# A change to a kernel

A Trainium2 kernel in raw Bass for eight cores. Each change is traced through the code before it is run; then its result is given, and at the end why.

## The inputs

From the reference program:

~~~python
D_MODEL = 1024
BATCH = 8
SEQ = 2048
DEPTH = 1
N_MEM = 256
D_MIX = D_MODEL
D_HGRN = D_MIX // 2
D_POOL = D_MIX - D_HGRN
HGRN_HEADS = 4
HGRN_HEAD_DIM = D_HGRN // HGRN_HEADS
CHUNK = 64
POOL_WINDOWS = (2, 4, 8, 16)
POOL_GROUPS = len(POOL_WINDOWS)
POOL_GROUP_DIM = D_POOL // POOL_GROUPS
D_IN_PROJ = 4 * D_HGRN + D_POOL
D_FF = ((8 * D_MODEL // 3 + 255) // 256) * 256
XA_HEADS = 4
XA_HEAD_DIM = D_MODEL // XA_HEADS
ALPHA = (2.0 * DEPTH) ** 0.25
BETA = (8.0 * DEPTH) ** -0.25
LN_EPS = 1e-5
RMS_EPS = 1e-6
def setup_inputs(seed: int = 0) -> dict:
    key = jax.random.key(seed)
    ks = jax.random.split(key, 26)
    L = DEPTH
    nrm = lambda k, shape, scale: jax.random.normal(k, shape, jnp.float32) * scale
    return {
        "x": nrm(ks[0], (BATCH, SEQ, D_MODEL), 1.0),
        "mem": nrm(ks[1], (BATCH, N_MEM, D_MODEL), 1.0),
        "w_ffn1_in": nrm(ks[2], (L, D_MODEL, 2 * D_FF), D_MODEL ** -0.5),
        "w_ffn1_out": nrm(ks[3], (L, D_FF, D_MODEL), BETA * D_FF ** -0.5),
        "ln1_g": 1.0 + nrm(ks[4], (L, D_MODEL), 0.02),
        "ln1_b": nrm(ks[5], (L, D_MODEL), 0.02),
        "w_mix_in": nrm(ks[6], (L, D_MODEL, D_IN_PROJ), D_MODEL ** -0.5),
        "hgrn_lb": nrm(ks[7], (L + 1, D_HGRN), 0.5),
        "hgrn_gnorm": 1.0 + nrm(ks[8], (L, HGRN_HEAD_DIM), 0.02),
        "pool_w": nrm(ks[9], (L, POOL_GROUPS, POOL_GROUP_DIM, POOL_GROUP_DIM), POOL_GROUP_DIM ** -0.5),
        "pool_scale": 1.0 + nrm(ks[10], (L, D_POOL), 0.1),
        "w_mix_out": nrm(ks[11], (L, D_MIX, D_MODEL), BETA * D_MIX ** -0.5),
        "ln2_g": 1.0 + nrm(ks[12], (L, D_MODEL), 0.02),
        "ln2_b": nrm(ks[13], (L, D_MODEL), 0.02),
        "xa_wq": nrm(ks[14], (L, D_MODEL, D_MODEL), D_MODEL ** -0.5),
        "xa_wk": nrm(ks[15], (L, D_MODEL, D_MODEL), D_MODEL ** -0.5),
        "xa_wv": nrm(ks[16], (L, D_MODEL, D_MODEL), BETA * D_MODEL ** -0.5),
        "xa_wo": nrm(ks[17], (L, D_MODEL, D_MODEL), BETA * D_MODEL ** -0.5),
        "ln3_g": 1.0 + nrm(ks[18], (L, D_MODEL), 0.02),
        "ln3_b": nrm(ks[19], (L, D_MODEL), 0.02),
        "w_ffn2_in": nrm(ks[20], (L, D_MODEL, 2 * D_FF), D_MODEL ** -0.5),
        "w_ffn2_out": nrm(ks[21], (L, D_FF, D_MODEL), BETA * D_FF ** -0.5),
        "ln4_g": 1.0 + nrm(ks[22], (L, D_MODEL), 0.02),
        "ln4_b": nrm(ks[23], (L, D_MODEL), 0.02),
    }
~~~

## The kernel

This version passes the check below. Parts that the changes do not touch are left out, as marked.

~~~python
from contextlib import ExitStack
import numpy as np
import concourse.bass as bass
import concourse.mybir as mybir
from concourse.bass_utils import run_bass_kernel_spmd
F32 = mybir.dt.float32
BF16 = mybir.dt.bfloat16
I32 = mybir.dt.int32
AF = mybir.ActivationFunctionType
ALU = mybir.AluOpType
AX = mybir.AxisListType
D = 1024
KC = 8
DFF = 2816
JC = 22
NMEM = 256
ALPHA = 2.0 ** 0.25
# ... lines 18 to 24 left out
S = 2048
NT = S // 128
TG = 512
F1 = 12.0
HT = 228.4
STEP = 3.46
YT = 4.75
# ... lines 32 to 34 left out
M0 = F1 + 2 * HT - PACE["lead"]
# ... lines 36 to 46 left out
HT2 = 40 * STEP2 + 16 * YT
MIX = dict(sc=-3.688, mask=-1.008, pm=1.775, add=3.666, mul=0.982, sb=7.196, o=4.872, osq=6.569, ostd=6.688, osg=2.552,
# ... lines 49 to 52 left out
LN = dict(mom=0.285, var=1.827, std=1.7, cen=3.588, nrm=6.78, nb=8.565, store=8.235, tr=11.686)
def t_ffn(f, half, s):
    if f == 0:
        return F1 + HT * half + (STEP * s if half or s > 3 else (-5.0, -2.4, 11.0, 11.8)[s])
    if half:
        return F2 + HT2 + STEP * s
    return F2 + FX[s] if s < 4 else F2 + STEP2 * (s - 4)
def t_y(g, nh):
    if g < 16 or g >= 48:
        f, i = (0, g) if g < 16 else (1, g - 48)
        return t_ffn(f, i // 8, 44) + (2 * (i % 8) + nh) * YT
    if g < 32:
        return t_tile(g - 16) + MIX["out"] + 1.8 * nh
    return t_a(g - 32) + ATT["out"] + 1.8 * nh
def t_res(g, nh):
    return t_y(g, nh) + (4.8 if g < 16 or g >= 48 else 1.75)
# ... lines 69 to 74 left out
SEQ = sorted(range(64), key=lambda g: t_y(g, 0))
AT = {g: n for n, g in enumerate(SEQ)}
def t_x(tt):
    if tt < 8:
        return (0.0, 1.0, 5.0, 6.0, 9.2, 9.6, 15.2, 15.6)[tt]
    return F1 + 105.0 + 7.0 * (tt - 8)
FIRST = ((0, 0, 2.5), (0, 1, 7.0), (1, 0, 8.0), (1, 1, 10.0), (2, 0, 15.0), (3, 0, 17.0), (2, 1, 23.0), (3, 1, 24.0))
def step(f, half, s):
    if (f, half) == (1, 0) and s < 8:
        return s % 4, s // 4
    return 2 * (s // 4) + s % 2, s // 2 % 2
def hslot(f, j):
    if f == 0 or j >= 12:
        return j
    return j + 8 if j < 4 else j - 4
def last_use(f, half, j):
    return max(s for s in range(44) if step(f, half, s)[0] == j)
PROJ_AT = dict(f=(0.922, 8.689, 8.227, 7.889), i=(13.675, 22.59, 23.323, 20.219), q=(33.534, 31.608, 34.035, 34.056),
               g=(25.598, 43.601, 44.871, 53.435), v=(45.622, 47.826, 42.212, 53.869))
PROJ = sorted([(kind, j, off) for kind, offs in PROJ_AT.items() for j, off in enumerate(offs)], key=lambda t: t[2])
MIXW = dict(tanh=2.283, log=12.566, log_h=-2.629, cum=16.346, cum_h=0.151, exp=22.126, exp_h=1.446, nexp=22.057, kd=19.87,
            kd_h=4.419, gl=17.547, g=25.861, kt=24.626, kt_h=12.333, qd=-0.33)
T_Q = [off for kind, j, off in PROJ if kind == "q"]
PREP = [("mt", ti) for ti in range(2)]
for kind1, kind2 in (("kt", "k2"), ("vt", "v2")):
    for hp in range(2):
        PREP += [(kind1, hp, dc) for dc in range(4)]
# ... lines 102 to 108 stand in the diff
        k = next(gen, None)
        if k is not None:
            heads.append((k, i, gen))
    while heads:
        head = min(heads, key=lambda t: t[:2])
        heads.remove(head)
        k = next(head[2], None)
        if k is not None:
            heads.append((k, head[1], head[2]))
def bank_table():
    plan = []
    for tt in range(NT):
        plan.append((t_x(tt), 4 + tt % 2, ("x", tt)))
    for f in range(2):
        for half in range(2):
            for s in range(44):
                plan.append((t_ffn(f, half, s), s % 2, ("gate", f, half, s)))
                plan.append((t_ffn(f, half, s) + STEP / 2, 2 + s % 2, ("up", f, half, s)))
    for g in range(64):
        for nh in range(2):
            plan.append((t_y(g, nh), 6 + nh, ("y", g, nh)))
    for p in range(len(PREP)):
        plan.append((t_prep(p), 4 + p % 2, ("prep", p)))
    for u in range(4):
        for n, (kind, j, off) in enumerate(PROJ):
            plan.append((t_w(u) + off, n % 2, (kind, u, j)))
    for i in range(NT):
        b = t_tile(i)
        plan.append((b + MIX["sc"], PB["sc"], ("sc", i)))
        if i < NT - 1:
            plan.append((b + MIX["pm"], PB["pm"], ("pm", i)))
        plan.append((b + MIX["o"], PB["o"], ("o", i)))
        plan.append((b + MIX["pool"], PB["pool"], ("pool", i)))
    for i in range(NT):
        for hp in range(2):
            plan.append((t_a(i) + 1.75 * hp, PB["as1" if i < 8 else "as2"] + hp, ("as", i, hp)))
    count = [0] * 8
    table = {}
    for slot, bank, key in sorted(plan):
        table[key] = (bank, count[bank])
        count[bank] += 1
    return table
def build():
    nc = bass.Bass("TRN2", target_bir_lowering=False)
    def din(name, shape):
        return nc.dram_tensor(name, list(shape), F32, kind="ExternalInput").ap()
    x_d = din("x", [S, D])
    mem_d = din("mem", [NMEM, D])
    wf_in_d = [din("wf1_in", [JC, 128, KC * 256]), din("wf2_in", [JC, 128, KC * 256])]
    wf_out_d = [din("wf1_out", [128, JC * D]), din("wf2_out", [128, JC * D])]
# ... lines 159 to 164 left out
    wo_d = din("wo", [2, 128, 4 * D])
# ... lines 166 to 169 left out
    out_d = nc.dram_tensor("out", [S, D], F32, kind="ExternalOutput").ap()
# ... lines 171 to 176 left out
    with st:
        AW = 53200
        arena = st.enter_context(nc.sbuf_tensor("arena", [128, AW], F32))
        psb = [st.enter_context(nc.psum_tensor(f"ps{i}", [128, 512], F32))[:] for i in range(8)]
        sems = {}
        def sem(name):
            if name not in sems:
                sems[name] = st.enter_context(nc.semaphore(name))
            return sems[name]
        class Alloc:
            def __init__(self, base, end):
                self.off = base
                self.end = end
            def view(self, words, dt, shape):
                v = arena[:, self.off:self.off + words]
                if dt is not F32:
                    v = v.bitcast(dt)
                self.off += words
                assert self.off <= self.end, f"region overflow {self.off} {self.end}"
                if len(shape) == 2:
                    return v.rearrange("p (a b) -> p a b", a=shape[0])
                if len(shape) == 3:
                    return v.rearrange("p (a b c) -> p a b c", a=shape[0], b=shape[1])
                return v
            def f32(self, *shape):
                return self.view(int(np.prod(shape)), F32, shape)
            def bf16(self, *shape):
                return self.view(int(np.prod(shape)) // 2, BF16, shape)
        A = Alloc(0, AW)
        XT = A.bf16(KC, S)
        identB = A.bf16(128)
        zt = [A.f32(D) for _ in range(4)]
        nb = [A.bf16(D) for _ in range(2)]
        gain = A.f32(D)
        shift = A.f32(D)
        stat = [A.f32(4) for _ in range(4)]
# ... lines 213 to 218 stand in the diff
        lbt = A.f32(4)
        fsc = A.f32(4)
        fbi = A.f32(4)
        nfac = A.f32(4)
        scanmask = A.bf16(TG)
        P_WI = A.off
        P_SG = P_WI + 4096
        P_H = P_SG + 1024
        P_WO = P_H + 11264
        P_S = P_WO + 11264
        P_END = P_S + 9728
        assert P_END <= AW, P_END
        A = Alloc(P_WI, P_S)
        wi = [A.bf16(KC, 256) for _ in range(4)]
        sg = [A.f32(TG), A.f32(TG)]
        H = A.bf16(JC, 1024)
        wo = A.bf16(JC, D)
        A = Alloc(P_S, P_END)
# ... lines 237 to 240 left out
        A = Alloc(A.off - 2048, P_END)
        xb = [A.bf16(D) for _ in range(8)]
        A = Alloc(P_S, P_S + 4096)
        identF = A.f32(128)
        iotf = A.f32(128)
        ioti = arena[:, A.off:A.off + 128].bitcast(I32)
        A.off += 128
# ... lines 248 to 251 left out
        bstage = arena[:, A.off:A.off + 1152]
# ... lines 253 to 257 left out
        A = Alloc(P_END - 2048, P_END)
# ... lines 259 to 261 left out
        A = Alloc(P_WI, P_H)
# ... lines 263 to 265 left out
        A = Alloc(P_H, P_S)
# ... lines 267 to 269 left out
        P_E = A.off
        E = A.f32(4, TG)
        P_Q = A.off
        qd = [A.bf16(4, TG), qd1]
        P_K = A.off
        kd0 = A.bf16(4, TG)
        assert A.off == P_WO
# ... lines 277 to 281 left out
        bands = arena[:, A.off:A.off + 1152]
# ... lines 283 to 292 left out
        G = A.f32(4, NT)
        A = Alloc(P_S, P_END)
# ... lines 295 to 298 left out
        A = Alloc(P_S, P_END)
        K2 = A.bf16(KC, D)
        V2 = A.bf16(KC, D)
        A = Alloc(P_E, P_WO)
# ... lines 303 to 306 left out
        A = Alloc(P_WO + 18 * 512, P_S)
# ... lines 308 to 319 left out
        def ps(key):
            return psb[BANK[key][0]]
        def full(key):
            return sem(f"ps{BANK[key][0]}_full")
        def free(key):
            return sem(f"ps{BANK[key][0]}_free")
        def before(key):
            return BANK[key][1]
        def after(key):
            return BANK[key][1] + 1
        def bank_free(e, key):
            if before(key):
                e.wait_ge(free(key), before(key))
        def mm_chain(e, out, pairs):
            n = len(pairs)
            ins = None
            for i, (l, r) in enumerate(pairs):
                ins = e.matmul(out, l, r, start=(i == 0), stop=(i == n - 1))
            return ins
        def transposes(e, key, tiles):
            v = ps(key).bitcast(BF16)
            ins = None
            for n, src in enumerate(tiles):
# ... lines 343 to 346 left out
        def ln_gain_pool(e):
            for l, name in ((0, "0"), (1, "1"), (2, "2a"), (2, "2b"), (3, "3")):
                if name == "0":
                    yield F1 + 70.0
                    e.wait_ge(full(("up", 0, 0, 18)), after(("up", 0, 0, 18)))
# ... lines 352 to 354 left out
                else:
                    last = {"1": 15, "2b": 31, "3": 47}[name]
                    yield t_res(last, 1) + 9.0 if l < 3 else t_ffn(1, 0, 30)
                    e.wait_ge(sem("ln_out"), AT[last] + 1)
# ... lines 359 to 367 left out
        def z_load(e, n):
            g = SEQ[n]
            rows = slice((g % 16) * 128, (g % 16) * 128 + 128)
            return e.dma_start(out=zt[n % 4], in_=(x_d if g < 16 else res_d)[rows, :])
        def ln_load_sp(e):
            for n in range(64):
                g = SEQ[n]
                if n < 4:
                    if n % 2 == 0:
                        yield -100.0 + 1.5 * n
                        if n == 2:
                            e.wait_ge(sem("z_load0"), 16)
                        z_load(e, n).then_inc(sem(f"z_load{n % 4}"), 16)
                    continue
                yield max(t_y(g, 0) - 14.0, t_res(SEQ[n - 4], 1) + 6.3)
                e.wait_ge(sem(f"z_store{n % 4}"), 16 * (n // 4))
                nb_done(e, n - 4)
                z_load(e, n).then_inc(sem(f"z_load{n % 4}"), 16)
        def ln_load_act(e):
            for n in (1, 3):
                yield -101.5 + 1.5 * n
                if n == 3:
                    e.wait_ge(sem("z_load1"), 16)
                z_load(e, n).then_inc(sem(f"z_load{n % 4}"), 16)
# ... lines 392 to 399 stand in the diff
                for nh in range(2):
                    yield t_res(g, nh)
# ... lines 402 to 407 stand in the diff
            for nh in range(2):
                e.wait_ge(free(("y", g, nh)), after(("y", g, nh)))
        def nb_free(e, n):
            if n >= 2:
                xt_done(e, SEQ[n - 2])
# ... lines 413 to 418 stand in the diff
                        e.wait_ge(sem("ln_var"), n - 1)
# ... lines 420 to 429 stand in the diff
                s = stat[n % 4]
                e.wait_ge(sem("ln_var"), n + 1)
                e.tensor_scalar(s[:, 2:3], s[:, 1:2], LN_EPS, None, ALU.add).then_inc(sem("ln_st"), 1)
                e.wait_ge(sem("ln_st"), n + 1)
                e.tensor_tensor(s[:, 3:4], s[:, 2:3], mhalf[:, 0:1], ALU.pow).then_inc(sem("ln_rstd"), 1)
        def ln_norm_dve(e):
            for n, g in enumerate(SEQ):
                z = zt[n % 4]
                s = stat[n % 4]
                l = g // 16
                g_by, s_by, name = norm_of(g)
# ... lines 441 to 446 stand in the diff
                e.wait_ge(sem("ln_cen"), n + 1)
                e.wait_ge(sem(f"ln_shift{name}"), 16)
                e.scalar_tensor_tensor(z, z, s[:, 3:4], s_by, ALU.mult, ALU.add).then_inc(sem("ln_out"), 1)
                if l < 2:
                    yield r + LN["nb"]
                    e.wait_ge(sem("ln_out"), n + 1)
                    nb_free(e, n)
                    e.tensor_copy(nb[n % 2], z).then_inc(sem("ln_nb"), 1)
        def ln_nb_pool(e):
            for n, g in enumerate(SEQ):
                if g // 16 == 2:
                    yield t_res(g, 1) + LN["nb"]
                    e.wait_ge(sem("ln_out"), n + 1)
                    nb_free(e, n)
                    e.tensor_copy(nb[n % 2], zt[n % 4]).then_inc(sem("ln_nb_pool"), 1)
        def ln_tr_sp(e):
            for n, g in enumerate(SEQ):
                if g >= 48:
                    continue
                yield t_res(g, 1) + LN["tr"]
                nb_done(e, n)
                t0 = (g % 16) * 128
                e.dma_start_transpose(out=XT[:, :, t0:t0 + 128], in_=nb[n % 2]).then_inc(sem(f"xt{n % 2}"), 16)
        def xt_done(e, g):
            e.wait_ge(sem(f"xt{AT[g] % 2}"), 16 * (AT[g] // 2 + 1))
        def x_load_pool(e):
            for tt in range(4, NT):
# ... lines 474 to 477 left out
        def x_cast_dve(e):
            for tt in range(4):
                yield t_x(tt) - 0.5 - tt % 2
                e.wait_ge(sem(f"z_load{tt}"), 16)
                e.tensor_copy(xb[tt], zt[tt]).then_inc(sem("x_cast"), 1)
        def x_tr_pe(e):
            for tt in range(NT):
# ... lines 485 to 492 left out
                bank_free(e, key)
                transposes(e, key, [xb[tt % 8][:, c * 128:(c + 1) * 128] for c in range(KC)]).then_inc(full(key), 1)
        def x_xt_act(e):
            for tt in range(NT):
                if tt in (0, 1, 2, 3, 4, 6):
                    continue
# ... lines 499 to 501 left out
                e.activation(XT[:, :, tt * 128:(tt + 1) * 128], bank_bf16(key, KC), AF.Identity).then_inc(free(key), 1)
        def x_xt_dve(e):
            for tt in (0, 1, 2, 3, 4, 6):
                yield t_x(tt) + 1.0
                key = ("x", tt)
                e.wait_ge(full(key), after(key))
                e.tensor_copy(XT[:, :, tt * 128:(tt + 1) * 128], bank_bf16(key, KC)).then_inc(free(key), 1)
        def ffn_a_pe(e, f):
            for half in range(2):
                for s in range(4 if (f, half) == (0, 0) else 0, 44):
                    j, tg = step(f, half, s)
                    ld = half * JC + j
                    w = wi[ld % 4]
                    t0 = half * 1024 + tg * TG
                    yield t_ffn(f, half, s)
                    if s in (0, 4 if (f, half) == (1, 0) else 2):
                        for t in range(t0 // 128, t0 // 128 + 4):
                            if f == 0:
# ... lines 520 to 526 stand in the diff
                    mm_chain(e, ps(key), [(w[:, k, 0:128], XT[:, k, tok]) for k in range(KC)]).then_inc(full(key), 1)
                    yield t_ffn(f, half, s) + STEP / 2
                    key = ("up", f, half, s)
                    bank_free(e, key)
# ... lines 531 to 537 stand in the diff
                    key = (part, 0, 0, s)
# ... lines 539 to 545 stand in the diff
                                   [(wi[j][:, k, n * 128:(n + 1) * 128], XT[:, k, t0:t0 + 256]) for k in range(KC)])
                    if c:
                        ins.then_inc(full(key), 1)
        def ffn_silu_act(e, f):
            for half in range(2):
                for s in range(44):
                    yield t_ffn(f, half, s) + 1.9
                    n = half * 44 + s
                    key = ("gate", f, half, s)
                    e.wait_ge(full(key), after(key))
                    if n >= 2:
                        old = ("up", f, (n - 2) // 44, (n - 2) % 44)
                        e.wait_ge(free(old), after(old))
                    if f == 0 or half:
                        e.activation(sg[n % 2], ps(key), AF.Silu).then_inc(free(key), 1)
                    else:
                        if n == 0:
                            e.wait_ge(sem("m_qd"), 16)
                        e.activation(sg[n % 2], ps(key), AF.Tanh, scale=0.5).then_inc(sem("f_th"), 1)
        def ffn_h_dve(e, f):
            for half in range(2):
                for s in range(44):
                    yield t_ffn(f, half, s) + 3.7
                    n = half * 44 + s
                    j, tg = step(f, half, s)
                    gk, uk = ("gate", f, half, s), ("up", f, half, s)
                    factor = 0.5
                    if f == 1 and half == 0:
                        e.wait_ge(sem("f_th"), n + 1)
                        e.scalar_tensor_tensor(sg[n % 2], sg[n % 2], 1.0, ps(gk), ALU.add, ALU.mult).then_inc(free(gk), 1)
                        factor = 0.25
                    e.wait_ge(free(gk), after(gk))
                    e.wait_ge(full(uk), after(uk))
                    if half:
                        last = ("y", 48 * f + 7, 1)
                        e.wait_ge(full(last), after(last))
                    e.scalar_tensor_tensor(H[:, hslot(f, j), tg * TG:(tg + 1) * TG], sg[n % 2], factor, ps(uk), ALU.mult, ALU.mult).then_inc(
                        free(uk), 1)
        def ffn_out_pe(e, f):
            for i in range(NT):
                half, t0 = i // 8, (i % 8) * 128
                for nh in range(2):
                    key = ("y", 48 * f + i, nh)
                    yield t_y(48 * f + i, nh)
                    for last in range(40 + 2 * ((i % 8) // 4), 42 + 2 * ((i % 8) // 4)):
# ... lines 591 to 604 stand in the diff
                    ph, pj = (ld - 4) // JC, (ld - 4) % JC
                    s1 = last_use(f, ph, pj)
                    yield t_ffn(f, ph, s1) + 3.5
                    key = ("up", f, ph, s1)
                    e.wait_ge(full(key), after(key))
                e.dma_start(out=wi[ld % 4].rearrange("p k n -> p (k n)"), in_=wf_in_d[f][ld % JC]).then_inc(
                    sem(f"f{f}_wi{ld % 4}"), 16)
        def ffn_wo_pool(e, f):
            for j in range(JC):
                if f == 0:
                    yield F1 + 12.0 + 5.0 * j
                else:
                    yield F2 + 7.6 * j if j < 18 else max(t_res(47, 1), F2 + 130.0) + 7.6 * (j - 18)
                if f == 1 and j in (0, 18):
                    res_done(e, 31 if j == 0 else 47)
                e.dma_start(out=wo[:, j, :], in_=wf_out_d[f][:, j * D:(j + 1) * D]).then_inc(sem(f"f{f}_wo"), 16)
        LOADS = [("kt", 0), ("k2", 0), ("kt", 1), ("k2", 1), ("vt", 0), ("v2", 0), ("vt", 1), ("v2", 1), ("wv", 0)]
        LOAD_IN = [wk_d[0], wqT_d[0], wk_d[1], wqT_d[1], wv_d[0], wo_d[0], wv_d[1], wo_d[1], wvT_d]
# ... lines 623 to 625 left out
        def pieces_of(ld):
            return [p for p, piece in enumerate(PREP) if piece[0] != "mt" and load_of(piece) == ld]
        def prep_load_pool(e):
# ... lines 629 to 633 left out
            for ld in range(9):
                if ld < 2:
                    yield t_prep(0) - 28.0 + ld
                    e.wait_ge(sem("band_st"), 16)
                else:
                    last = ("prep", pieces_of(ld - 2)[-1])
                    yield t_prep(last[1]) + 1.0
                    e.wait_ge(full(last), after(last))
                e.dma_start(out=sw[ld % 2].rearrange("p (r e) -> p r e", e=2048),
                            in_=LOAD_IN[ld].rearrange("p (r e) -> p r e", e=2048)).then_inc(sem(f"prep_w{ld % 2}"), 16)
        def prep_pe(e):
            for p, piece in enumerate(PREP):
# ... lines 646 to 648 left out
                bank_free(e, key)
# ... lines 650 to 652 left out
                else:
                    ld = load_of(piece)
                    e.wait_ge(sem(f"prep_w{ld % 2}"), 16 * (ld // 2 + 1))
                    if kind in ("kt", "vt"):
                        e.wait_ge(free(("prep", 1)), after(("prep", 1)))
                    elif kind in ("k2", "v2"):
                        made = PREP.index(("kt" if kind == "k2" else "vt", piece[1] // 2, 3))
                        e.wait_ge(free(("prep", made)), after(("prep", made)))
                    if kind in ("kt", "vt"):
                        w = sw[ld % 2].rearrange("p (k n) -> p k n", k=KC)
                        dc = piece[2]
                        ins = mm_chain(e, ps(key)[:, :NMEM], [(w[:, k, dc * 128:(dc + 1) * 128], memT[:, k, :]) for k in range(KC)])
                    elif kind == "k2":
                        w = sw[ld % 2].rearrange("p (d n) -> p d n", d=4)
                        hl, cp = piece[1] % 2, piece[2]
                        for cc in range(2):
                            c = 2 * cp + cc
                            ins = mm_chain(e, ps(key)[:, cc * NMEM:(cc + 1) * NMEM],
                                           [(w[:, 2 * hl + dd, c * 128:(c + 1) * 128], kvT[:, 2 * hl + dd, :]) for dd in range(2)])
                    elif kind == "v2":
                        w = sw[ld % 2].rearrange("p (d n) -> p d n", d=4)
                        hl, mi, nh = piece[1] % 2, piece[2] // 2, piece[2] % 2
                        ins = mm_chain(e, ps(key), [(kvT[:, 2 * hl + dd, mi * 128:(mi + 1) * 128],
                                                     w[:, 2 * hl + dd, nh * 512:(nh + 1) * 512]) for dd in range(2)])
                    else:
                        w = sw[ld % 2].rearrange("p (g n) -> p g n", g=4)
                        c = piece[1]
                        e.wait_ge(sem("poolw_b"), 1)
                        for g2 in range(4):
                            ins = mm_chain(e, ps(key)[:, g2 * 128:(g2 + 1) * 128],
                                           [(w[:, g2, c * 128:(c + 1) * 128], poolw_b[:, g2 * 128:(g2 + 1) * 128])])
                ins.then_inc(full(key), 1)
        def prep_act(e):
            for p, piece in enumerate(PREP):
# ... lines 687 to 708 left out
                ins.then_inc(free(key), 1)
        def prep_store_sp(e):
            last = {}
            for p, piece in enumerate(PREP):
# ... lines 713 to 716 left out
            for (kind, n), p in sorted(last.items(), key=lambda t: t[1]):
                yield t_prep(p) + 2.5
                key = ("prep", p)
                e.wait_ge(free(key), after(key))
# ... lines 721 to 727 left out
        def const_pool(e):
# ... lines 729 to 739 left out
            yield F1 + 30.0
# ... lines 741 to 746 left out
            for g2, w in enumerate(POOL_W):
                yield F1 + 31.0 + g2
# ... lines 749 to 753 left out
                e.tensor_scalar(b0[:, g2, :], cwin[:, g2, :], 1.0 / w, None, ALU.mult).then_inc(sem("konst"), 1)
                e.wait_ge(sem("konst"), n + 2)
                e.tensor_tensor(bandA_s[:, g2, :], b0[:, g2, :], identF, ALU.subtract).then_inc(sem("konst"), 1)
            yield F1 + 40.0
            e.wait_ge(sem("konst"), 16)
            e.wait_ge(sem("rcw"), 8)
            e.tensor_tensor(b0, cwin, rcw, ALU.mult).then_inc(sem("konst"), 1)
            e.wait_ge(sem("konst"), 17)
            e.tensor_tensor(b0, b0, identF.unsqueeze(1).to_broadcast([128, 4, 128]), ALU.subtract).then_inc(sem("konst"), 1)
# ... lines 763 to 767 left out
            e.tensor_tensor(band0l_s, b0, b0b, ALU.subtract).then_inc(sem("konst"), 1)
            for g2, w in enumerate(POOL_W):
                yield F1 + 44.0 + g2
# ... lines 771 to 778 left out
            yield F1 + 50.0
# ... lines 780 to 783 left out
        def const_dve(e):
            yield F1 + 19.0
            e.wait_ge(sem("cols"), 16)
            e.tensor_tensor(lbt, cols[:, C_LBA:C_LBA + 4], cols[:, C_LBB:C_LBB + 4], ALU.subtract).then_inc(sem("lb"), 1)
            yield F1 + 30.0
            e.wait_ge(sem("lb_th"), 1)
            e.tensor_scalar(fsc, lbt, -0.25, 0.25, ALU.mult, ALU.add)
            e.tensor_scalar(fbi, lbt, 0.25, 0.75, ALU.mult, ALU.add)
            e.tensor_scalar(nfac, lbt, 0.25, -0.25, ALU.mult, ALU.add).then_inc(sem("lb"), 1)
            for g2, w in enumerate(POOL_W):
                yield F1 + 34.0 + g2
# ... lines 795 to 801 left out
            e.tensor_tensor(poolw_b, poolw_f, psc_b, ALU.mult).then_inc(sem("poolw_b"), 1)
        def const_act(e):
# ... lines 804 to 806 left out
            yield F1 + 20.0
            e.wait_ge(sem("lb"), 1)
            e.activation(lbt, lbt, AF.Tanh, scale=0.5).then_inc(sem("lb_th"), 1)
        def const_sp(e):
            yield -99.0
            e.dma_start(out=cols, in_=cols_d).then_inc(sem("cols"), 16)
            yield F1 + 60.0
# ... lines 814 to 825 left out
        def mix_load_pool(e):
            lastp = ("prep", len(PREP) - 1)
            for n, k in enumerate("fiqg"):
# ... lines 829 to 836 left out
            yield F1 + 2 * HT + 0.5
# ... lines 838 to 845 left out
            for nh in range(2):
                yield F1 + 2 * HT + 1.0 + nh
                e.dma_start(out=wmo[:, nh].rearrange("p k n -> p (k n)").rearrange("p (r e) -> p r e", e=2048),
                            in_=wmo_d[nh].rearrange("p (r e) -> p r e", e=2048)).then_inc(sem(f"mix_o{nh}"), 16)
        def att_load_pool(e):
            for kind, to, src, name, part in (("f", K2, k2_d, "k2", 0), ("i", V2, v2_d, "v2", 0), ("q", K2, k2_d, "k2", 1),
# ... lines 852 to 855 left out
                rows = slice(4 * part, 4 * part + 4)
                e.dma_start(out=to[:, rows, :].rearrange("p k n -> p (k n)"),
                            in_=src[:, part * 4096:(part + 1) * 4096]).then_inc(sem(name), 16)
        def mix_proj_pe(e):
            for u in range(4):
                for kind, j, off in PROJ:
                    yield t_w(u) + off
                    key = (kind, u, j)
                    if off == PROJ[0][2]:
# ... lines 865 to 867 left out
                    bank_free(e, key)
                    if kind in "fq":
                        tok = slice(u * TG, (u + 1) * TG)
                        pairs = [(wm[kind][:, k, j * 128:(j + 1) * 128], XT[:, k, tok]) for k in range(KC)]
                    else:
                        tok = slice(u * TG + j * 128, u * TG + (j + 1) * 128)
                        pairs = [(XT[:, k, tok], wm[kind][:, k, :]) for k in range(KC)]
                    mm_chain(e, ps(key), pairs).then_inc(full(key), 1)
        def mix_proj_act(e):
            for u in range(4):
                for kind, j, off in PROJ:
                    yield t_w(u) + off + MIXW["tanh"]
# ... lines 880 to 894 left out
                    elif kind == "g":
                        if n >= 4:
                            e.wait_ge(free(("o", n - 4)), after(("o", n - 4)))
# ... lines 898 to 902 left out
                    ins.then_inc(free(key), 1)
        def mix_log_act(e):
            for u in range(4):
                for h in range(4):
                    yield t_w(u) + MIXW["log"] + MIXW["log_h"] * h
                    e.wait_ge(free(("f", u, h)), after(("f", u, h)))
# ... lines 909 to 926 left out
        def mix_cum_dve(e):
            for u in range(4):
                for h in range(4):
# ... lines 930 to 936 left out
                    e.tensor_tensor_scan(C[:, h, :], scanmask, C[:, h, :], 0.0, ALU.mult, ALU.add).then_inc(sem("m_scan"), 1)
# ... lines 938 to 942 left out
                    e.tensor_tensor(first, first, last.rearrange("p (t c) -> p t c", c=2)[:, :, 0:1].to_broadcast([128, 4, 64]),
                                    ALU.subtract).then_inc(sem("m_cum"), 1)
        def mix_kd_dve(e):
            for u in range(4):
                for h in range(4):
# ... lines 948 to 954 left out
                    e.scalar_tensor_tensor(kd[u % 2][:, h, :], th[:, h, :], 1.0, C[:, h, :], ALU.subtract, ALU.mult).then_inc(
                        sem("m_kd"), 1)
        def mix_qd_dve(e):
            for u in range(4):
                for h in range(4):
# ... lines 960 to 962 left out
                    e.wait_ge(free(key), after(key))
# ... lines 964 to 967 left out
                    e.scalar_tensor_tensor(qd[u % 2][:, h, :], sq[n % 2], nfac[:, h:h + 1], E[:, h, :], ALU.mult,
                                           ALU.mult).then_inc(sem("m_qd"), 1)
        def mix_decay_pool(e):
            for u in range(4):
# ... lines 972 to 976 left out
                e.tensor_tensor(Gl, pairs[:, :, :, 0], pairs[:, :, :, 1], ALU.add).then_inc(sem("m_gl"), 1)
# ... lines 978 to 995 left out
        def mix_sc_pe(e):
            for i in range(NT):
                u, t0 = i // 4, (i % 4) * 128
# ... lines 999 to 1002 left out
                bank_free(e, key)
                for h in range(4):
                    e.matmul(ps(key)[0:64, h * 128:(h + 1) * 128], kd[u % 2][:, h, t0:t0 + 64], qd[u % 2][:, h, t0:t0 + 128],
                             start=True, stop=True)
                    ins = e.matmul(ps(key)[64:128, h * 128 + 64:(h + 1) * 128], kd[u % 2][:, h, t0 + 64:t0 + 128],
                                   qd[u % 2][:, h, t0 + 64:t0 + 128], start=True, stop=True)
                ins.then_inc(full(key), 1)
        def mix_mask_dve(e):
            for i in range(NT):
# ... lines 1012 to 1020 left out
                e.copy_predicated(sT[i % 2], mask.bitcast(I32).unsqueeze(1).to_broadcast([128, 4, 128]),
                                  ps(key).rearrange("p (a b) -> p a b", a=4)).then_inc(free(key), 1)
        def i_done(e, i):
            key = ("i", i // 4, i % 4)
            e.wait_ge(free(key), after(key))
        def mix_pm_pe(e):
            for i in range(NT - 1):
# ... lines 1028 to 1033 left out
                bank_free(e, key)
# ... lines 1035 to 1038 left out
        def mix_state_dve(e):
            for i in range(NT - 1):
                key = ("pm", i)
                yield t_tile(i) + MIX["add"]
# ... lines 1043 to 1048 left out
                e.tensor_tensor(Sf, Sf, ps(key).rearrange("p (a b) -> p a b", a=4), ALU.add).then_inc(free(key), 1)
                yield t_tile(i) + MIX["mul"]
                e.wait_ge(free(key), after(key))
                e.wait_ge(sem("m_g"), (i + 1) // 4 + 1)
                e.tensor_tensor(Sf, Sf, G[:, :, i + 1:i + 2].to_broadcast([128, 4, 128]), ALU.mult).then_inc(sem("m_smul"), 1)
        def mix_sb_pool(e):
            for i in range(NT - 1):
# ... lines 1056 to 1060 left out
        def mix_o_pe(e):
            for i in range(NT):
                u, t0 = i // 4, (i % 4) * 128
# ... lines 1064 to 1066 left out
                e.wait_ge(free(("sc", i)), after(("sc", i)))
# ... lines 1068 to 1072 left out
                bank_free(e, key)
                for h in range(4):
                    e.matmul(o[:, h * 128:(h + 1) * 128], sT[i % 2][:, h, :], itok[i % 6][:, h * 128:(h + 1) * 128],
                             start=(h == 0), stop=False, skip_group_check=True)
                for h in range(4):
                    ins = e.matmul(o[:, h * 128:(h + 1) * 128], qd[u % 2][:, h, t0:t0 + 128], Sb[i % 2][:, h, :],
                                   start=False, stop=(h == 3), skip_group_check=True)
                ins.then_inc(full(key), 1)
        def mix_osq_act(e):
            for i in range(NT):
# ... lines 1083 to 1092 left out
        def mix_orstd_pool(e):
            for i in range(NT):
# ... lines 1095 to 1099 left out
                e.tensor_scalar(o[:, 4:8], o[:, 0:4], RMS_EPS, None, ALU.add).then_inc(sem("m_oeps"), 1)
# ... lines 1101 to 1105 left out
                e.wait_ge(free(key), after(key))
                e.tensor_tensor(sgf[i % 4], sgf[i % 4], o[:, 8:12].unsqueeze(2).to_broadcast([128, 4, 128]), ALU.mult).then_inc(
                    sem("m_sgr"), 1)
        def mix_on_dve(e):
            for i in range(NT):
# ... lines 1111 to 1114 left out
                e.tensor_tensor(on[i % 2].rearrange("p (a b) -> p a b", a=4), ps(key).rearrange("p (a b) -> p a b", a=4),
                                sgf[i % 4], ALU.mult).then_inc(free(key), 1)
        def mix_on_sp(e):
            for i in range(NT):
                yield t_tile(i) + MIX["on_tr"]
                e.wait_ge(free(("o", i)), after(("o", i)))
                mt_free(e, i)
                e.dma_start_transpose(out=MT[i % 2][:, 0:4, :], in_=on[i % 2]).then_inc(sem(f"m_ont{i % 2}"), 16)
        def mix_gnorm_dve(e):
            for nh in range(2):
# ... lines 1125 to 1127 left out
                rows = wmo[:, nh, 0:4, :].rearrange("p k n -> p (k n)")
                e.tensor_scalar(rows, rows, cols[:, C_GN:C_GN + 1], None, ALU.mult).then_inc(sem("wmo_gn"), 1)
# ... lines 1130 to 1133 left out
        def mix_pool_pe(e):
            for i in range(NT):
# ... lines 1136 to 1138 left out
                e.wait_ge(free(vk), after(vk))
                if i == 0:
                    e.wait_ge(sem("bands"), 16)
                bank_free(e, key)
                for g2 in range(4):
                    out = ps(key)[:, g2 * 128:(g2 + 1) * 128]
                    ch = slice(g2 * 128, (g2 + 1) * 128)
                    if i == 0:
                        ins = mm_chain(e, out, [(vtok[0][:, ch], band0h[:, g2, :]), (vtok[0][:, ch], band0l[:, g2, :])])
                    else:
                        ins = mm_chain(e, out, [(vtok[i % 6][:, ch], bandA[:, g2, :]),
                                                (vtok[(i - 1) % 6][:, ch], bandB[:, g2, :])])
                ins.then_inc(full(key), 1)
        def mix_pool_act(e):
            for i in range(NT):
# ... lines 1154 to 1157 left out
                e.activation(MT[i % 2][:, 4:8, :], ps(key).rearrange("p (a b) -> p a b", a=4), AF.Identity).then_inc(free(key), 1)
        def mix_out_pe(e):
            for i in range(NT):
                for nh in range(2):
                    yield t_y(16 + i, nh)
                    key = ("y", 16 + i, nh)
                    e.wait_ge(sem(f"m_ont{i % 2}"), 16 * (i // 2 + 1))
                    e.wait_ge(free(("pool", i)), after(("pool", i)))
                    e.wait_ge(sem("wmo_gn"), nh + 1)
                    bank_free(e, key)
                    mm_chain(e, ps(key), [(MT[i % 2][:, k, :], wmo[:, nh, k, :]) for k in range(KC)]).then_inc(full(key), 1)
        def att_sc_pe(e):
            for i in range(NT):
                for hp in range(2):
# ... lines 1172 to 1175 left out
                    bank_free(e, key)
                    mm_chain(e, ps(key), [(XT[:, k, i * 128:(i + 1) * 128], K2[:, k, hp * 512:(hp + 1) * 512]) for k in range(KC)]).then_inc(
                        full(key), 1)
        def att_max_dve(e):
            for i in range(NT):
                a = astat[i % 2]
                for hp in range(2):
# ... lines 1183 to 1185 left out
                    if i >= 2:
                        e.wait_ge(free(("as", i - 2, hp)), after(("as", i - 2, hp)))
                    e.tensor_reduce(a[:, 4 + 2 * hp:6 + 2 * hp], ps(key).rearrange("p (a b) -> p a b", a=2), AX.X, ALU.max,
                                    negate=True).then_inc(sem("a_nmx"), 1)
        def att_exp_act(e):
            for i in range(NT):
                a = astat[i % 2]
                for h in range(4):
# ... lines 1194 to 1197 left out
                    if h == 0:
# ... lines 1199 to 1203 left out
                        if i == 8:
                            for k in ("o", "pool"):
                                e.wait_ge(full((k, 15)), after((k, 15)))
                            e.wait_ge(sem("m_smul"), NT - 1)
                            e.wait_ge(sem("m_sb"), NT - 1)
                    ins = e.activation(exps(i)[:, h, :], ps(key)[:, (h % 2) * NMEM:(h % 2 + 1) * NMEM], AF.Exp,
                                       bias=a[:, 4 + h:5 + h], accum_out=a[:, 8 + h:9 + h])
                    if h % 2:
                        ins.then_inc(free(key), 1)
        def att_rec_dve(e):
            for i in range(NT):
                a = astat[i % 2]
                yield t_a(i) + ATT["rec"]
                for hp in range(2):
                    e.wait_ge(free(("as", i, hp)), after(("as", i, hp)))
# ... lines 1219 to 1221 left out
        def att_norm_act(e):
            for i in range(NT):
# ... lines 1224 to 1229 left out
        def att_et_sp(e):
            for i in range(NT):
# ... lines 1232 to 1240 left out
        def att_out_pe(e):
            for i in range(NT):
                for nh in range(2):
                    yield t_y(32 + i, nh)
# ... lines 1245 to 1247 left out
                    bank_free(e, key)
                    mm_chain(e, ps(key), [(exps_t(i)[:, c, :], V2[:, c, nh * 512:(nh + 1) * 512]) for c in range(KC)]).then_inc(
# ... lines 1250 to 1255 left out
                  att_sc_pe(e), att_out_pe(e), ffn_a_pe(e, 1), ffn_out_pe(e, 1))
        @block.scalar
        def _(e):
            weave(ln_load_act(e), const_act(e), x_xt_act(e), ffn_silu_act(e, 0), prep_act(e),
                  mix_proj_act(e), mix_log_act(e), mix_exp_act(e), mix_decay_act(e), mix_osq_act(e), mix_pool_act(e),
                  att_exp_act(e), att_norm_act(e), ffn_silu_act(e, 1))
        @block.vector
        def _(e):
            weave(const_dve(e), x_cast_dve(e), x_xt_dve(e), ffn_h_dve(e, 0), ln_res_dve(e), ln_mom_dve(e), ln_norm_dve(e),
                  mix_cum_dve(e), mix_kd_dve(e), mix_qd_dve(e), mix_mask_dve(e), mix_state_dve(e), mix_on_dve(e), mix_gnorm_dve(e),
                  att_max_dve(e), att_rec_dve(e), ffn_h_dve(e, 1))
        @block.gpsimd
        def _(e):
            weave(ln_gain_pool(e), const_pool(e), x_load_pool(e), ffn_wi_pool(e, 0), ffn_wo_pool(e, 0), ln_stat_pool(e), ln_nb_pool(e), prep_load_pool(e),
                  mix_load_pool(e), att_load_pool(e), mix_decay_pool(e), mix_sb_pool(e), mix_orstd_pool(e),
                  ffn_wi_pool(e, 1), ffn_wo_pool(e, 1))
        @block.sync
        def _(e):
# ... lines 1274 to 1280 stand in the diff
    kc = K // 128
    a = w.reshape(kc, 128, nblk, width).transpose(2, 1, 0, 3)
    return np.ascontiguousarray(a.reshape(nblk, 128, kc * width))
def _blk_rows(w, nblk):
    K, N = w.shape
    kc = K // 128 // nblk
    a = w.reshape(nblk, kc, 128, N).transpose(0, 2, 1, 3)
    return np.ascontiguousarray(a.reshape(nblk, 128, kc * N))
def prep_weights(inp):
    f = lambda a: np.asarray(a, dtype=np.float32)
    out = {}
    for i, nm in ((1, "w_ffn1"), (2, "w_ffn2")):
        w_in = f(inp[nm + "_in"])[0]
        g = w_in[:, :DFF].reshape(KC, 128, JC, 1, 128)
        u = w_in[:, DFF:].reshape(KC, 128, JC, 1, 128)
        blk = np.concatenate([g, u], axis=3).transpose(2, 1, 0, 3, 4).reshape(JC, 128, KC * 256)
        out[f"wf{i}_in"] = np.ascontiguousarray(blk)
# ... lines 1298 to 1305 left out
    out["wo"] = _blk_rows(f(inp["xa_wo"])[0], 2)
# ... lines 1307 to 1319 left out
def kernel(**inputs):
# ... lines 1321 to 1328 left out
    for b in range(B):
# ... lines 1330 to 1332 left out
        in_maps.append(m)
    res = run_bass_kernel_spmd(nc, in_maps, core_ids=list(range(B)))
    return np.stack([np.asarray(r["out"], dtype=np.float32) for r in res.results], axis=0)
~~~

## The check

Each version is built for the chip and then run in the instruction-level simulator with its race detector on. The run must end, and the outputs must be finite and agree with the reference within bounds. A version can fail by a data race, a semaphore race, a deadlock, NaN or inf, wrong values, a read of memory that it has not written, or a refusal by the build. The simulator fills memory that was never written with NaN and refuses most reads of bytes that still belong to an earlier tile.

## Change 1, to the kernel above

~~~diff
--- before.py
+++ after.py
@@ -102,7 +102,7 @@
         PREP += [(kind2, 2 * hp + hl, n) for hl in range(2) for n in range(4)]
 PREP += [("wv", c) for c in range(8)]
 def t_prep(p):
-    return F1 + 168.0 + 3.5 * p
+    return F1 + 168.0 + YT * min(p, 13) + 3.5 * max(p - 13, 0)
 def weave(*streams):
     heads = []
     for i, gen in enumerate(streams):
@@ -213,6 +213,7 @@
         moments = [A.f32(12) for _ in range(2)]
         ostat = [A.f32(12) for _ in range(2)]
         astat = [A.f32(16) for _ in range(2)]
+        moments4 = arena[:, A.off - 32:A.off - 8]
         mhalf = A.f32(4)
         warm = A.f32(4)
         cols = A.f32(NCOLS)
@@ -392,8 +393,14 @@
         def ln_store_sp(e):
             for n, g in enumerate(SEQ):
                 yield t_res(g, 1) + LN["store"]
+                rows = slice((g % 16) * 128, (g % 16) * 128 + 128)
+                if n == 63:
+                    for c in range(2):
+                        e.wait_ge(sem("ln_out"), n + 1 + c)
+                        e.dma_start(out=out_d[rows, 512 * c:512 * c + 512], in_=zt[n % 4][:, 512 * c:512 * c + 512]).then_inc(
+                            sem(f"z_store{n % 4}"), 16)
+                    continue
                 e.wait_ge(sem("ln_out"), n + 1)
-                rows = slice((g % 16) * 128, (g % 16) * 128 + 128)
                 e.dma_start(out=(out_d if g >= 48 else res_d)[rows, :], in_=zt[n % 4]).then_inc(sem(f"z_store{n % 4}"), 16)
         def ln_res_dve(e):
             for n, g in enumerate(SEQ):
@@ -402,6 +409,18 @@
                     key = ("y", g, nh)
                     cs = slice(nh * 512, nh * 512 + 512)
                     e.wait_ge(sem(f"z_load{n % 4}"), 16 * (n // 4 + 1))
+                    if (n, nh) == (63, 1):
+                        z = zt[n % 4][:, 512:768]
+                        e.wait_ge(sem("y_last"), 1)
+                        e.scalar_tensor_tensor(z, z, ALPHA, ps(key)[:, 0:256], ALU.mult, ALU.add).then_inc(sem("res_last"), 1)
+                        e.wait_ge(sem("res_last"), 1)
+                        e.bn_stats(moments4[:, 12:18], z).then_inc(sem("ln_mom"), 1)
+                        z = zt[n % 4][:, 768:1024]
+                        e.wait_ge(full(key), after(key))
+                        e.scalar_tensor_tensor(z, z, ALPHA, ps(key)[:, 256:512], ALU.mult, ALU.add).then_inc(free(key), 1)
+                        e.wait_ge(free(key), after(key))
+                        e.bn_stats(moments4[:, 18:24], z).then_inc(sem("ln_mom"), 1)
+                        continue
                     e.wait_ge(full(key), after(key))
                     e.scalar_tensor_tensor(zt[n % 4][:, cs], zt[n % 4][:, cs], ALPHA, ps(key), ALU.mult, ALU.add).then_inc(free(key), 1)
         def res_done(e, g):
@@ -413,6 +432,14 @@
         def ln_mom_dve(e):
             for n, g in enumerate(SEQ):
                 for nh in range(2):
+                    if n == 63:
+                        if nh == 0:
+                            yield t_res(g, 0) + LN["mom"]
+                            e.wait_ge(free(("y", g, 0)), after(("y", g, 0)))
+                            for c in range(2):
+                                e.bn_stats(moments4[:, 6 * c:6 * c + 6], zt[n % 4][:, 256 * c:256 * c + 256]).then_inc(
+                                    sem("ln_mom"), 1)
+                        continue
                     yield t_res(g, nh) + LN["mom"]
                     e.wait_ge(free(("y", g, nh)), after(("y", g, nh)))
                     if n >= 2:
@@ -420,10 +447,10 @@
                     e.bn_stats(moments[n % 2][:, 6 * nh:6 * nh + 6], zt[n % 4][:, nh * 512:nh * 512 + 512]).then_inc(
                         sem("ln_mom"), 1)
                 yield t_res(g, 1) + LN["var"]
-                e.wait_ge(sem("ln_mom"), 2 * n + 2)
+                e.wait_ge(sem("ln_mom"), 2 * n + (2 if n < 63 else 4))
                 if n >= 4:
                     e.wait_ge(sem("ln_out"), n - 3)
-                e.bn_aggr(stat[n % 4][:, 0:2], moments[n % 2]).then_inc(sem("ln_var"), 1)
+                e.bn_aggr(stat[n % 4][:, 0:2], moments[n % 2] if n < 63 else moments4).then_inc(sem("ln_var"), 1)
         def ln_stat_pool(e):
             for n, g in enumerate(SEQ):
                 yield t_res(g, 1) + LN["std"]
@@ -441,6 +468,15 @@
                 r = t_res(g, 1)
                 yield r + LN["cen"]
                 e.wait_ge(sem("ln_rstd"), n + 1)
+                if n == 63:
+                    for c in range(2):
+                        cs = slice(512 * c, 512 * c + 512)
+                        e.scalar_tensor_tensor(z[:, cs], z[:, cs], s[:, 0:1], g_by[:, cs], ALU.subtract, ALU.mult).then_inc(
+                            sem("ln_cen"), 1)
+                        e.wait_ge(sem("ln_cen"), n + 1 + c)
+                        e.scalar_tensor_tensor(z[:, cs], z[:, cs], s[:, 3:4], s_by[:, cs], ALU.mult, ALU.add).then_inc(
+                            sem("ln_out"), 1)
+                    continue
                 e.wait_ge(sem(f"ln_gain{name}"), 16)
                 e.scalar_tensor_tensor(z, z, s[:, 0:1], g_by, ALU.subtract, ALU.mult).then_inc(sem("ln_cen"), 1)
                 yield r + LN["nrm"]
@@ -520,7 +556,7 @@
                                 e.wait_ge(free(("x", t)), after(("x", t)))
                             else:
                                 xt_done(e, 32 + t)
-                    e.wait_ge(sem(f"f{f}_wi{ld % 4}"), 16 * (ld // 4 + 1))
+                    e.wait_ge(sem(f"f{f}_wi{ld % 4}"), 16 * (ld // 4 + (0 if (f, ld % 4) == (0, 0) else 1)))
                     tok = slice(t0, t0 + TG)
                     key = ("gate", f, half, s)
                     bank_free(e, key)
@@ -531,7 +567,16 @@
                     mm_chain(e, ps(key), [(w[:, k, 128:256], XT[:, k, tok]) for k in range(KC)]).then_inc(
                         full(key), 1)
         def ffn_first_pe(e):
-            for s, c, at in FIRST:
+            for half in range(2):
+                for n, part in enumerate(("gate", "up")):
+                    yield FIRST[0][2] + 0.2 * half + 0.1 * n
+                    for t in range(2):
+                        e.wait_ge(free(("x", t)), after(("x", t)))
+                    e.wait_ge(sem(f"f0_wi0{'ab'[half]}"), 16)
+                    for k in range(4 * half, 4 * half + 4):
+                        e.matmul(ps((part, 0, 0, 0))[:, 0:256], wi[0][:, k, n * 128:(n + 1) * 128], XT[:, k, 0:256],
+                                 start=(k == 0), stop=(k == 7), skip_group_check=True)
+            for s, c, at in FIRST[1:]:
                 tg, j = s // 2, s % 2
                 t0 = tg * TG + c * 256
                 for n, part in enumerate(("gate", "up")):
@@ -539,7 +584,7 @@
                     yield at + 0.5 * n
                     for t in range(t0 // 128, t0 // 128 + 2):
                         e.wait_ge(free(("x", t)), after(("x", t)))
-                    e.wait_ge(sem(f"f0_wi{j}"), 16)
+                    e.wait_ge(sem("f0_wi1" if j else "f0_wi0b"), 16)
                     if c == 0:
                         bank_free(e, key)
                     ins = mm_chain(e, ps(key)[:, c * 256:c * 256 + 256],
@@ -591,14 +636,28 @@
                         e.wait_ge(free(("up", f, half, last)), after(("up", f, half, last)))
                     e.wait_ge(sem(f"f{f}_wo"), 16 * JC)
                     bank_free(e, key)
+                    if (f, i, nh) == (1, NT - 1, 1):
+                        for c in range(2):
+                            n0 = 512 + 256 * c
+                            mm_chain(e, ps(key)[:, 256 * c:256 * c + 256],
+                                     [(H[:, hslot(f, j), t0:t0 + 128], wo[:, j, n0:n0 + 256]) for j in range(JC)]).then_inc(
+                                sem("y_last") if c == 0 else full(key), 1)
+                        continue
                     mm_chain(e, ps(key), [(H[:, hslot(f, j), t0:t0 + 128], wo[:, j, nh * 512:(nh + 1) * 512]) for j in range(JC)]).then_inc(
                         full(key), 1)
         def ffn_wi_pool(e, f):
             for ld in range(2 * JC):
+                if (f, ld) == (0, 0):
+                    yield -100.0
+                    for q in range(2):
+                        part = slice(1024 * q, 1024 * q + 1024)
+                        e.dma_start(out=wi[0].rearrange("p k n -> p (k n)")[:, part], in_=wf_in_d[0][0][:, part]).then_inc(
+                            sem(f"f0_wi0{'ab'[q]}"), 16)
+                    continue
                 if ld < 4:
                     yield (-100.0, -98.0, -81.5, -79.5)[ld] if f == 0 else F2 + WI2[ld]
                     if f == 0 and ld == 1:
-                        e.wait_ge(sem("f0_wi0"), 16)
+                        e.wait_ge(sem("f0_wi0b"), 16)
                     if f == 1:
                         e.wait_ge(sem("m_kd"), 16)
                 else:
@@ -1274,7 +1333,7 @@
             weave(const_sp(e), ln_load_sp(e), ln_store_sp(e), ln_tr_sp(e), prep_store_sp(e),
                   mix_kt_sp(e), mix_on_sp(e), att_et_sp(e))
             for b in range(4):
-                e.wait_ge(sem(f"z_store{b}"), 16 * 16)
+                e.wait_ge(sem(f"z_store{b}"), 16 * (16 + b // 3))
     return nc
 def _blk_cols(w, nblk, width):
     K, N = w.shape
~~~

### Trace

1. The hunks in order.
- `t_prep`: prep slots 0 to 13 spaced by `YT`; later ones shifted (banks 4 and 5, weave order).
- `moments4`: a 24-word view of `arena` ending 8 words before `A.off`, taken after `astat`.
- `ln_store_sp`: n = 63 stored as two DMAs on `z_store3`, waiting on `ln_out` 64 and 65.
- `ln_res_dve`: (63, 1) done as two 256-column pieces, with `y_last`, `res_last`, `ln_mom`.
- `ln_mom_dve`: n = 63 uses four `bn_stats`; the wait becomes 130.
- `ln_norm_dve`: n = 63 done in two 512-column halves.
- `ffn_a_pe`, `ffn_first_pe`, `ffn_wi_pool`: load 0 split over `f0_wi0a` and `f0_wi0b`.
- `ffn_out_pe`: the last y of f = 1, nh = 1 done as two chains in one bank.
- Tail wait on `z_store3`: 16·17.

2. `t_prep`. `PREP` has 2 + 2·2·(4+8) + 8 = 58 pieces. The last was at F1 + 367.5 and is now at F1 + 168 + 61.75 + 154 = F1 + 383.75. Is the order still monotone? Yes, with steps of 4.75 and then 3.5. Loads follow through `t_prep(last[1]) + 1.0`, and `bank_table` sorts by the same function. Second-half FFN matmuls sit in banks 0 to 3 and y in 6 and 7, so banks 4 and 5 keep their order through prep. The `yield` in the first loop of `mix_load_pool` is left out; nothing printed forms a cycle.

3. `moments4`. `astat` is the last allocation before it: 2·16 = 32 words. The view is therefore all of `astat[0]` plus `astat[1][0:8]`. Can attention still use those words? The last users are exp, reciprocal and norm for tiles 14 and 15. Norm feeds `att_et_sp`, then `att_out_pe`, then y 46 and 47, their layer norm, `xt_done(e, 32 + t)`, the FFN 2 matmuls, and y 63. The DVE writes come after `free(("y", 63, 0))`, which follows `full` of that key. The chain orders them. `mhalf` starts 8 words later and is untouched.

4. `ln_mom` counts. n = 0..62 give 126. n = 63 gives two from `ln_mom_dve` and two from `ln_res_dve`: 130, matching `2 * n + 4`. Could an early n = 63 increment satisfy the n = 62 wait of 126? With base B = `t_ffn(1,1,44)`, the n = 62 wait is issued at B + 61.75 + 4.8 + 1.827 = B + 68.4. The first n = 63 increment comes at B + 66.5 + 4.8 + 0.285 = B + 71.6, later in the same generator, and (63, 1) runs at B + 76. All are on DVE, with the wait earlier in program order. Closed. `bn_aggr` gets four groups of six over equal 256-column counts, so mean and variance agree.

5. Norm and store. For c = 0 `ln_cen` reaches 64 and is waited at 64, then `ln_out` reaches 64. For c = 1 both reach 65. The store waits `n + 1 + c` = 64, 65, so each half is complete before its DMA. The skipped gain and shift waits were made by n = 62 under name "3" on the same engine. While the first DMA reads columns 0:512, DVE works on 512:1024, so they are disjoint.

6. `z_store3`. The fifteen stores n = 3..59 give 240; n = 63 adds 32: 272 = 16·(16 + 1). Two DMAs in flight share this semaphore, which the Trainium skill (DMA: Bandwidth & Descriptors) warns makes an intermediate count ambiguous. The only later wait is the full 272, so both have landed.

7. Split load 0. `part` is 1024 columns, i.e. k = 0..3 and k = 4..7 at 256 each. The half = 0 matmuls wait `f0_wi0a`, half = 1 wait `f0_wi0b`. Accumulation is `start=(k == 0)` in bank 0 (gate) and bank 2 (up), separate banks, so interleaving clears no foreign bits. The removed `bank_free` had before = 0, because these are the first entries of banks 0 and 2. FIRST[1] (c = 1) starts columns 256:512 after c = 0 is complete and increments `full` once. With j = 0, it waits `f0_wi0b`; PE has already waited for a.

8. `f0_wi0` counts. Loads 4, 8, ..., 40 give ten increments of 16. `ffn_a_pe` waits 16·(ld // 4): ld = 4 gives 16 and ld = 40 gives 160. ld = 0 does not occur there for f = 0, since s begins at 4 and `step` gives j = 2. Load 1 waits on `f0_wi0b`. Whether a left-out line names `f0_wi0` is not visible.

9. The last y. `("y", 63, 1)` is in bank 6 + 1 = 7. PE runs chain c = 0, 22 matmuls into `ps(key)[:, 0:256]`, whose last matmul increments `y_last`. It goes straight on to chain c = 1, 22 matmuls into `[:, 256:512]`. Does the second `start=True` spoil the first result? The written bits of the bank are cleared but the data stays, and nothing accumulates into the first half again. The values hold.

10. Does anything keep DVE away from bank 7 while chain c = 1 writes it? DVE does `e.wait_ge(sem("y_last"), 1)` and then `e.scalar_tensor_tensor(z, z, ALPHA, ps(key)[:, 0:256], ...)`. That wait orders the read after chain c = 0 only. Between the two chains PE has no wait: its `bank_free` came before the loop. `full(key)` is waited only before the second piece. So the read of columns 0:256 and the 22 writes of columns 256:512 are unordered, on the same bank and all 128 partitions.

11. Do disjoint columns excuse this? The Trainium skill (PSUM — Partial Sum Buffer) says no: a TensorE write and a VectorE read of one bank and quadrant at once collide, even with disjoint columns, and a read may return wrong data. Its rule is to guard by bank and quadrant, not by address. Would they really meet in time? Chain c = 1 is 22 matmuls of 256 columns, at 256 / 2.4 ≈ 107 ns each, about 2.3 µs. The DVE read becomes ready as that chain starts and takes well under that. DVE's prior work for tile 63 nh = 0 was due some 4.5 µs earlier by the weave times, so overlap is expected.

12. Is there another possible order? The second DVE piece waits for `full` and is clean. The `res_last` and `free` waits before the `bn_stats` calls close those reads. Only the first piece is exposed.

13. Weighing: the counts, the reuse of `astat`, the weight split and the store all close. What remains is the bank 7 overlap between PE's second chain and DVE's first read, unordered on any schedule. The forecast is a PSUM bank conflict reported as a data race; the residual doubt is whether the detector judges by bank or by bytes.

Verdict before the run: it fails with a data race (chance of passing: 23 in 100).

### Result

The version failed with a data race.

~~~text
PsumBankConflict: PSUM bank conflict (core 0): DVE READ(ps7) and the earlier PE WRITE(ps7) both use PSUM bank 7, partitions 0-31, and nothing orders them: the earlier instruction is PE instruction #6561 and engine DVE is only synchronized with PE instructions through #6540.
Prior Instruction I-8362 :  PE Matmult out=[dt.float32@ps7_set+256:[[512, 128], [1, 256]]] in=[dt.bfloat16@arena_set+85648:[[106400, 128], [1, 256]], dt.bfloat16@arena_set+63248:[[106400, 128], [1, 128]]] start_tensor_calc=False stop_tensor_calc=False tile_size=(128, 128) tile_position=(0, 0) 
Current Instruction I-12547 : DVE TensorScalarPtr out=[dt.float32@arena_set+11840:[[53200, 128], [1, 256]]] in=[dt.float32@arena_set+11840:[[53200, 128], [1, 256]], 1.189207115002721, dt.float32@ps7_set:[[512, 128], [1, 256]]] op0=AluOpType.mult reverse0=False op1=AluOpType.add reverse1=False apply_transpose=False is_tensor_scalar_addr=False is_scalar_tensor_tensor=True is_tensor_tensor_scan=False negate_second_output=False  update:S[res_last]++1
~~~

## Trying a fix

Step 10 found this. PE #6540 ends the `y_last` chain; #6561 belongs to the chain writing `ps7_set+256` as DVE reads `ps7_set`. The first piece needs another bank: ps2, already released by the existing wait on `free(("up", 1, 1, 42))`, keeps both pieces overlapping.

~~~diff
--- before.py
+++ after.py
@@ -413,5 +413,5 @@
                         z = zt[n % 4][:, 512:768]
                         e.wait_ge(sem("y_last"), 1)
-                        e.scalar_tensor_tensor(z, z, ALPHA, ps(key)[:, 0:256], ALU.mult, ALU.add).then_inc(sem("res_last"), 1)
+                        e.scalar_tensor_tensor(z, z, ALPHA, ps(("up", 1, 1, 42))[:, 0:256], ALU.mult, ALU.add).then_inc(sem("res_last"), 1)
                         e.wait_ge(sem("res_last"), 1)
                         e.bn_stats(moments4[:, 12:18], z).then_inc(sem("ln_mom"), 1)
@@ -640,5 +640,5 @@
                         for c in range(2):
                             n0 = 512 + 256 * c
-                            mm_chain(e, ps(key)[:, 256 * c:256 * c + 256],
+                            mm_chain(e, ps(key if c else ("up", 1, 1, 42))[:, 256 * c:256 * c + 256],
                                      [(H[:, hslot(f, j), t0:t0 + 128], wo[:, j, n0:n0 + 256]) for j in range(JC)]).then_inc(
                                 sem("y_last") if c == 0 else full(key), 1)
~~~

DVE now reads bank 2 after `y_last` while PE writes bank 7. PE's wait for up 42 also follows the last earlier read of bank 2, and no count of `full` or `free` changes. No later FFN entry uses bank 2. The new risk is a hidden later user of that bank; a second fault in the final norm or store could also have been masked. Both look small. Chance of passing: 90 in 100.

The patched version passed the check.

The pass confirms that, with the first piece in bank 2, the conflict is gone and no second fault shows; the patched version was not run on a chip. It cures the fault, since DVE reads bank 2 while PE writes bank 7, and the overlap is kept. It gives up the bookkeeping of `bank_table`, where this use of bank 2 has no entry: a later user of the bank would not wait for it.

## Why change 1 failed

The deciding rule is from the Trainium skill's page on PSUM: guard by bank and quadrant, because a TensorE write and a VectorE read of one bank and quadrant collide even at disjoint columns.

Before change 1 a single chain wrote the whole bank, and DVE waited for `full(key)`, which its last matmul increments.

On a chip the harm comes where the two accesses overlap: that page records error 1004 and wrong data for such a read.

The trace in hindsight. The forecast was right, and steps 9 to 11 decided it. The result settles step 13's doubt "whether the detector judges by bank or by bytes": the columns are disjoint and it still reported. The patched version changed only where the first piece lives and passed, which agrees with step 13 that the counts, the reuse of `astat`, the weight split and the store close. What step 2 leaves open on `mix_load_pool` and step 8 on `f0_wi0` rests on left-out lines; the pass showed no fault there.

To carry over. When one PSUM bank's output is split into column pieces so that VectorE or ScalarE can start early, check that no TensorE write to that bank remains unordered with the read; disjoint columns do not help, while a separate bank does.
